# A change to a kernel

A Trainium2 kernel in Tile. Each change is traced through the code before it is run; then its result is given, and at the end why.

## The inputs

From the reference program:

~~~python
D_MODEL = 1024
BATCH = 1
SEQ = 256
DEPTH = 2
DEC_BATCH = 8
DEC_SEQ = 4
PAST_LEN = 2048
PAGE_SIZE = 128
EPS = 1e-6
N_MEM = 256
D_FF = 2816
DN_HEADS = 4
DN_DK = 128
DN_DV = 128
DN_CONV = 4
DN_CHUNK = 64
DN_QK_W = DN_HEADS * DN_DK
DN_V_W = DN_HEADS * DN_DV
DN_CONV_W = 2 * DN_QK_W + DN_V_W
SC_WIDTH = 512
SC_CONV = 3
MLA_HEADS = 8
MLA_Q_RANK = 256
MLA_KV_RANK = 256
MLA_NOPE = 64
MLA_ROPE = 32
MLA_V = 64
MLA_QK_HD = MLA_NOPE + MLA_ROPE
ROPE_THETA = 10000.0
Q_BLOCK = 128
MEM_HEADS = 4
MEM_HD = 128
MEM_W = MEM_HEADS * MEM_HD
N_BRANCH = 4
IN_SIZES = (DN_CONV_W, DN_V_W, DN_HEADS, DN_HEADS, SC_WIDTH, SC_WIDTH, SC_WIDTH,
            MLA_Q_RANK, MLA_KV_RANK, MLA_ROPE, MEM_W, N_BRANCH * D_MODEL)
N_IN = (DN_CONV_W + DN_V_W + 2 * DN_HEADS + 3 * SC_WIDTH + MLA_Q_RANK + MLA_KV_RANK
        + MLA_ROPE + MEM_W + N_BRANCH * D_MODEL)
kernel_name = 'hybrid_deltanet_conv_mla_memory_macaron_step'
F32 = jnp.float32
~~~

The reference program's inputs, by name, type and shape:

~~~text
x_prompt: float32 [1, 256, 1024]
x_sample: float32 [8, 4, 1024]
state_dn_S: float32 [2, 8, 4, 128, 128]
state_dn_conv: float32 [2, 8, 3, 1536]
state_sc_conv: float32 [2, 8, 2, 512]
cache_mla_ckv: float32 [2, 160, 128, 256]
cache_mla_krope: float32 [2, 160, 128, 32]
cache_mem_k: float32 [2, 8, 256, 4, 128]
cache_mem_v: float32 [2, 8, 256, 4, 128]
page_table: int32 [8, 16]
mem_prompt: float32 [1, 256, 1024]
ffn1_norm: float32 [2, 1024]
ffn1_w_gu: float32 [2, 1024, 5632]
ffn1_w_down: float32 [2, 2816, 1024]
mix_norm: float32 [2, 1024]
w_in: float32 [2, 1024, 8744]
dn_conv_w: float32 [2, 4, 1536]
dn_A_log: float32 [2, 4]
dn_dt_bias: float32 [2, 4]
dn_norm: float32 [2, 128]
dn_w_out: float32 [2, 512, 1024]
sc_conv_w: float32 [2, 3, 512]
sc_w_out: float32 [2, 512, 1024]
mla_q_norm_a: float32 [2, 256]
mla_w_q_b: float32 [2, 256, 768]
mla_kv_norm_a: float32 [2, 256]
mla_w_kv_b: float32 [2, 256, 1024]
mla_q_norm: float32 [2, 96]
mla_k_norm: float32 [2, 96]
mla_w_out: float32 [2, 512, 1024]
mem_norm: float32 [2, 1024]
mem_w_kv: float32 [2, 1024, 1024]
mem_q_norm: float32 [2, 128]
mem_k_norm: float32 [2, 128]
mem_w_out: float32 [2, 512, 1024]
w_o: float32 [2, 1024, 1024]
ffn2_norm: float32 [2, 1024]
ffn2_w_gu: float32 [2, 1024, 5632]
ffn2_w_down: float32 [2, 2816, 1024]
~~~

## The kernel

This version passes the check below. Parts that the changes do not touch are left out, as marked.

~~~python
import numpy as np
import concourse.bass as bass
import concourse.tile as tile
from concourse import mybir
F32 = mybir.dt.float32
F32R = mybir.dt.float32r
BF16 = mybir.dt.bfloat16
I32 = mybir.dt.int32
AF = mybir.ActivationFunctionType
ALU = mybir.AluOpType
AX = mybir.AxisListType
PSUM = bass.MemoryType.PSUM
D, KD = 1024, 8
NFF = 22
TP, NB, TS = 256, 8, 4
NS = NB * TS
T = TP + NS
NH = 4
MH = 8
NPG = 16
EPS = 1e-6
BIG = 1.0e30
NCONV = 3 + TP + NB * 7
NSC = 2 + TP + NB * 6
RAW, SUB = 1024, 512
CONST_PARTS = [
    ("ident", 128), ("ones96", 128), ("ut64", 128), ("bo64", 128), ("ut4", 128), ("bo4", 128),
    ("newm", 32), ("repk", 128), ("repq", 128),
    ("blk4", 4), ("i32s", 32), ("bmp", 8), ("hm", 4), ("sel", 2), ("cs", T), ("kt", T), ("iota", 1), ("iota32", 1),
]
PAR_PARTS = [
    ("g_f1", 8), ("g_mix", 8), ("g_f2", 8), ("g_mem", 8), ("cw", 48), ("scw", 12), ("dng", 1), ("alog", 10),
    ("dtb", 10), ("qna", 2), ("kvna", 2), ("gq", 1), ("gk", 1), ("mqn", 1), ("mkn", 1),
]
def offsets(parts):
    out, n = {}, 0
    for name, w in parts:
        out[name] = (n, w)
        n += w
    return out, n
MASK_PARTS = [("lv", 768), ("bm", 256), ("mg64", 128), ("mg4", 128), ("causal", 256)]
CO, NCST = offsets(CONST_PARTS)
MO, NMSK = offsets(MASK_PARTS)
PO, NPAR = offsets(PAR_PARTS)
STEP_KEYS = {"mk": "memk", "di": "dnp", "mq": "mqp", "ml": "mlp"}
OUT_KEYS = {0: "dnout", 1: "scout", 2: "mlaout", 3: "memout"}
def weave(a, b, every=1):
    b = list(b)
    out = []
    for i, t in enumerate(a):
        out += t
        if i % every == every - 1 and b:
            out += b.pop(0)
    return out + [t for u in b for t in u]
def branch(br):
    u = [[("g", br, 0)]] + [[("g", br, m), ("y", br, m - 1)] for m in range(1, KD)]
    u[-1].append(("y", br, KD - 1))
    return u
def stage_ab():
    side = [[("mk", m)] for m in range(4)] + [[("mv",)]]
    side += [[("si", m, 0), ("si", m, 1)] if j == 0 else [("si", m, 2), ("sc", m)] for m in range(4) for j in range(2)]
    side += [[("kr",)], [("z", 0)], [("z", 1)]]
    mem = {1 + b: [("ms", b)] for b in range(NB)}
# ... lines 64 to 67 left out
    for t in range(14):
        a += [("di", t)] if t < 12 else []
        a += side.pop(0) if side and t else []
        a += [("dq", t - 3)] if 3 <= t < 11 else []
        a += [("dc", t - 2)] if t > 1 else []
        a += mem.get(t, [])
    tail = [[("mo", 2), ("mo", 3)], [("mh", 2)], [("mo", 4), ("mo", 5)], [("mh", 3)], [("mo", 6), ("mo", 7)]]
    return a + weave(side, tail)
def stage_c():
    a = [("ml", 0), ("ml", 1), ("qn",), ("ml", 2), ("ml", 3), ("kn",), ("z", 2), ("z", 3), ("g", 3, 0), ("dg",)]
    chain = [[("q", h), ("q", h + 1)] + [("qh", h - 2), ("qh", h - 1)] * (h > 0) for h in range(0, MH, 2)]
    chain += [[("kw",), ("qh", 6), ("qh", 7)], [("k", 0), ("k", 1), ("kh", 0), ("kh", 1)]]
    chain += [[("kh", 2), ("kh", 3), ("k", 2), ("k", 3)], [("kh", h) for h in range(4, MH)] + [("sp",)]]
    for h0 in (0, 4):
        chain += [[("a", h0)], [("b", h0, 0)], [("b", h0, 2)]]
    fill = branch(3)[1:] + branch(1)
    return a + weave(chain, fill)
# ... lines 85 to 102 left out
STAGE_AB, STAGE_C, STAGE_D = stage_ab(), stage_c(), stage_d()
def stream_plan():
    p = []
    def mats(key, ms, K=KD):
        for m in ms:
            p.extend((key, k, m) for k in range(K))
    def ffn(a, b):
        for j in range(NFF):
            mats(a, (j, NFF + j))
        mats(b, range(KD), NFF)
# ... lines 113 to 140 left out
class Stream:
    def __init__(self, nc, raw_pool, split_pool, dram, plan, ahead=3, raw_ahead=3):
        self.nc, self.rp, self.sp, self.dram, self.plan = nc, raw_pool, split_pool, dram, plan
        self.pos = self.n_sub = self.n_raw = 0
        self.ahead, self.raw_ahead = ahead, raw_ahead
        self.raw, self.sub = {}, {}
        self.total_raw = dram.shape[0]
    def load(self, upto):
        while self.n_raw < min(upto, self.total_raw):
            t = self.rp.tile([128, RAW], F32, tag="raw", name="wraw")
            self.nc.sync.dma_start(t, self.dram[self.n_raw])
            self.raw[self.n_raw] = t
            self.n_raw += 1
    def split(self, upto):
        nc = self.nc
        per = RAW // SUB
        while self.n_sub < min(upto, per * self.total_raw):
# ... lines 158 to 160 left out
            h = self.sp.tile([128, SUB], F32R, tag="wh", name="wh")
            lo = self.sp.tile([128, SUB], F32R, tag="wl", name="wl")
# ... lines 163 to 169 left out
    def take(self, key, k, m, n=1):
        want = self.plan[self.pos % len(self.plan)]
        assert want == (key, k, m), (want, key, k, m)
        s, c = divmod(self.pos, SUB // 128)
        assert (c + n) * 128 <= SUB
        self.split(s + 1 + self.ahead)
        self.pos += n
        h, lo = self.sub[s]
        return h[:, c * 128:(c + n) * 128], lo[:, c * 128:(c + n) * 128]
def program(tc, I, O):
    nc = tc.nc
    depth = I["par"].shape[0]
    TT, STT, TS_, MMUL = nc.vector.tensor_tensor, nc.vector.scalar_tensor_tensor, nc.vector.tensor_scalar, nc.tensor.matmul
    def pool(name, side="left", space=None, bufs=1):
        kw = dict(name=name, bufs=bufs, reuse_waits="tile")
        if space is not None:
            kw["space"] = space
        else:
            kw["side"] = side
        return tc.alloc_tile_pool(**kw)
    def mk(p, shape, name, dt=F32, bufs=None):
        kw = {} if bufs is None else {"bufs": bufs}
        return p.tile(shape, dt, tag=name, name=name, **kw)
    base = pool("base")
# ... lines 194 to 200 left out
    def M(name):
        o, w = MO[name]
        return msk[:, o:o + w]
    def C(name, a=None, b=None):
        o, w = CO[name]
        return cst[:, o + (a or 0):o + (w if b is None else b)]
    ident = C("ident")
    ones, eps = mk(base, [128, 128], "ones"), mk(base, [128, 2], "eps")
    nc.gpsimd.memset(ones, 1.0)
    nc.gpsimd.memset(eps[:, 0:1], EPS)
    nc.gpsimd.memset(eps[:, 1:2], 128 * EPS)
    eps_of = {EPS: 0, 128 * EPS: 1}
    x = mk(base, [128, KD, T], "x")
    W = Stream(nc, wraw, wsp, I["w"], stream_plan())
    def bc(ap, n):
        return ap.unsqueeze(len(ap.shape)).to_broadcast(list(ap.shape) + [n])
    def bcm(ap, n):
        s = list(ap.shape)
        return ap.unsqueeze(1).to_broadcast([s[0], n] + s[1:])
    def ax(shape, name="axp"):
        return psa.tile(shape, F32, tag="ax", name=name)
    def acc_bank(shape):
        return psb.tile(shape, F32, tag="acc", name="accp")
    def mul(out, a, b):
        TT(out=out, in0=a, in1=b, op=ALU.mult)
    def add(out, a, b):
        TT(out=out, in0=a, in1=b, op=ALU.add)
    def act(out, in_, f, **kw):
        nc.scalar.activation(out=out, in_=in_, func=f, **kw)
    def rsqrt(out, in_, scale, e, tmp):
        act(tmp, in_, AF.Ln, scale=scale, bias=eps[:in_.shape[0], eps_of[e]:eps_of[e] + 1])
        act(out, tmp, AF.Exp, scale=-0.5)
    def sigmoid_(t, in_):
        act(t, in_, AF.Exp, scale=-1.0)
        TS_(out=t, in0=t, scalar1=1.0e18, scalar2=None, op0=ALU.min)
        act(t, t, AF.Ln, bias=1.0)
        act(t, t, AF.Exp, scale=-1.0)
    def split(hi, lo, src):
        nc.scalar.copy(hi, src)
        TT(out=lo, in0=src, in1=hi.bitcast(F32), op=ALU.subtract)
    def mm3(ps, wh, wl, xh, xl, first, last):
        MMUL(ps, wh, xh, start=first, stop=False)
        MMUL(ps, wh, xl, start=False, stop=False)
        MMUL(ps, wl, xh, start=False, stop=last)
    def proj(key, m, K, xh, xl, n=T):
        ps = psm.tile([128, n], F32, tag="mm", name="mmps")
        for k in range(K):
            wh, wl = W.take(key, k, m)
            mm3(ps, wh, wl, xh[:, k, :], xl[:, k, :], k == 0, k == K - 1)
        return ps
    par_t = {}
    def load_par(l):
        if l < depth and l not in par_t:
            par_t[l] = mk(base, [128, NPAR], "par", bufs=2)
            nc.sync.dma_start(par_t[l], I["par"][l])
    def P(l, name, a=None, b=None):
        o, w = PO[name]
        return par_t[l][:, o + (a or 0):o + (w if b is None else b)]
    class Norm:
        def __init__(self, l, gain):
            self.l, self.g = l, gain
            self.hi = mk(base, [128, KD, T], "xh", F32R)
            self.lo = mk(base, [128, KD, T], "xl", F32R)
            self.acc = mk(base, [128, T], "nacc")
        def tile(self, m):
            g = P(self.l, self.g, m, m + 1)
            act(self.hi[:, m, :], x[:, m, :], AF.Copy, scale=g)
            STT(out=self.lo[:, m, :], in0=x[:, m, :], scalar=g, in1=self.hi[:, m, :].bitcast(F32),
                op0=ALU.mult, op1=ALU.subtract)
            if m == 0:
                act(self.acc, x[:, m, :], AF.Square)
            else:
                sq = mk(base, [128, T], "nsq", bufs=2)
                act(sq, x[:, m, :], AF.Square)
                add(self.acc, self.acc, sq)
        def finish(self):
            ps = ax([128, T])
            MMUL(ps, ones, self.acc, start=True, stop=True)
            t = mk(base, [128, T], "nsq", bufs=2)
            self.r = mk(base, [128, T], "nr", bufs=2)
            rsqrt(self.r, ps, 1.0 / D, EPS, t)
            return self
    def ffn(n, ka, kb, nxt):
# ... lines 284 to 298 left out
        for m in range(KD):
            ps = proj(kb, m, NFF, ah, al)
            STT(out=x[:, m, :], in0=ps, scalar=0.5, in1=x[:, m, :], op0=ALU.mult, op1=ALU.add)
            if nxt is not None:
                nxt.tile(m)
# ... lines 304 to 306 left out
    def mix(l, n, nxt):
# ... lines 308 to 312 left out
        pr, ss = slice(0, TP), slice(TP, T)
        def s288(name="t", bufs=4):
            return mk(mp, [128, T], name, bufs=bufs)
        def bo_pair(branch):
            bos[branch] = (mk(mp, [128, 4, T], "boh", F32R, bufs=2), mk(mp, [128, 4, T], "bol", F32R, bufs=2))
        def bo_put(branch, src, h, sl):
            hi, lo = bos[branch]
            split(hi[:, h, sl], lo[:, h, sl], src)
        def ppl(ps):
            return ps[:, :TP], ps[:, TP:T].rearrange("p (b t) -> p b t", t=TS)
        def small(p, name, w, bufs=2, parts=128):
            return mk(p, [parts, w], name, bufs=bufs)
        def rms(dst, src, gain, scale, eps, sq, t2):
            act(sq, src, AF.Square)
            ps = ax([128, sq.shape[1]])
            MMUL(ps, ones, sq, start=True, stop=True)
            rsqrt(sq, ps, scale, eps, t2)
            STT(out=dst, in0=src, scalar=gain, in1=sq, op0=ALU.mult, op1=ALU.mult)
        def gate(branch, m):
            g = gates_[branch, m] = s288("gt", 3)
            mul(g, proj("gate", branch * KD + m, KD, n.hi, n.lo), r)
            sigmoid_(g, g)
        def merge(branch, m):
            py = proj(OUT_KEYS[branch], m, 4, *bos[branch])
            g = gates_.pop((branch, m))
            if m not in started:
                started.add(m)
                mul(merged[:, m, :], py, g)
            else:
                mul(g, py, g)
                nc.gpsimd.tensor_tensor(out=merged[:, m, :], in0=merged[:, m, :], in1=g, op=ALU.add)
        def run(steps, handlers):
            for t in steps:
                handlers[t[0]](*t[1:])
        H = {"g": gate, "y": merge}
        dn = pool("dn", side="right")
        qk = mk(dn, [128, 2, NH, T], "qk")
# ... lines 350 to 366 left out
        bm = M("bm").rearrange("p (b j) -> p b j", b=NB)
# ... lines 368 to 393 left out
        def mem_k(m):
            mul(mK[:, m, :], proj("memk", m, KD, mh, ml, 256), rm)
            rms(mK[:, m, :], mK[:, m, :], P(l, "mkn"), 1.0 / 128, EPS, s288()[:, 0:256], s288()[:, 0:256])
            if m == 3:
                nc.sync.dma_start(O["mem_k"][l], mK)
        def mem_v():
            pv = [ax([128, 512]) for _ in range(2)]
            for k in range(KD):
                wh, wl = W.take("memv", k, 0, 4)
                for mt in range(2):
                    sl = slice(mt * 128, (mt + 1) * 128)
                    mm3(pv[mt], mh[:, k, sl], ml[:, k, sl], wh, wl, k == 0, k == KD - 1)
            for mt in range(2):
                act(mV[:, mt, :], pv[mt], AF.Copy, scale=rmt[:, mt:mt + 1])
            nc.sync.dma_start(O["mem_v"][l], mV)
            mw.release()
# ... lines 410 to 438 left out
        def dn_norm(m):
            g, i = divmod(m, 4)
            dst, sq = qk[:, 1 - g, i, :], held.pop(("sq", m))
            ps = ax([128, T])
            MMUL(ps, ones, sq, start=True, stop=True)
            rsqrt(sq, ps, 128.0 if g == 0 else 1.0, 128 * EPS if g == 0 else EPS, s288())
            mul(dst, dst, sq)
        def kr_in():
            mul(kab, proj("krab", 0, KD, n.hi, n.lo), r)
        def mem_q(m):
            mul(mq[:, m, :], proj("mqp", m, KD, n.hi, n.lo), r)
            rms(mq[:, m, :], mq[:, m, :], P(l, "mqn"), 1.0, 128 * EPS, s288(), s288())
# ... lines 451 to 472 left out
        def mem_scores(b):
            if b == 0:
                held["pss"] = acc_bank([128, 256])
            kc = mk(me, [128, NH, 256], "kc", bufs=2)
            nc.sync.dma_start(kc, I["mem_k"][l, b])
            qm = mk(me, [128, NH, NS], "qm", bufs=2)
            mul(qm, mq[:, :, TP:T], bcm(bm[:, b, :], NH))
            for h in range(NH):
                MMUL(held["pss"][32 * h:32 * h + 32, :], qm[:, h, :], kc[:, h, :], start=b == 0, stop=b == NB - 1)
# ... lines 482 to 536 left out
        def sc_conv(m):
            ub, t = held.pop(("ub", m)), held.pop(("sb", m))
            y = mk(sc, [128, NSC], "scy", bufs=2)
            TS_(out=y[:, :NO2], in0=ub[:, 0:NO2], scalar1=P(l, "scw", m, m + 1), scalar2=None, op0=ALU.mult)
            for j in range(1, 3):
                STT(out=y[:, :NO2], in0=ub[:, j:j + NO2], scalar=P(l, "scw", 4 * j + m, 4 * j + m + 1),
                    in1=y[:, :NO2], op0=ALU.mult, op1=ALU.add)
            ta, tb = ppl(t)
            nc.gpsimd.tensor_tensor(out=ta, in0=y[:, :TP], in1=ta, op=ALU.mult)
            nc.gpsimd.tensor_tensor(out=tb, in0=y[:, 2 + TP:].rearrange("p (b t) -> p b t", t=6)[:, :, :TS], in1=tb,
                                    op=ALU.mult)
            bo_put(1, t, m, slice(0, T))
        def z_in(m):
            mul(zs[:, m, :], proj("dnp", 12 + m, KD, n.hi, n.lo), r)
            e = s288()
            sigmoid_(e, zs[:, m, :])
            mul(zs[:, m, :], zs[:, m, :], e)
# ... lines 554 to 585 left out
        V = mk(pp, [128, 2, 512], "V")
        def mla_in(m):
            mul((cq, ckv)[m // 2][:, m % 2, :], proj("mlp", m, KD, n.hi, n.lo), r)
        def norm256(x_, gain, hi, lo):
            ps = ax([128, T])
            for k in range(2):
                sq = s288()
                act(sq, x_[:, k, :], AF.Square)
                MMUL(ps, ones, sq, start=k == 0, stop=k == 1)
            t, t2 = s288(), s288()
            rsqrt(t, ps, 1.0 / 256, EPS, t2)
            for k in range(2):
                STT(out=x_[:, k, :], in0=x_[:, k, :], scalar=P(l, gain, k, k + 1), in1=t, op0=ALU.mult,
                    op1=ALU.mult)
            split(hi, lo, x_)
        def q_norm():
            norm256(cq, "qna", cqh, cql)
        def kv_norm():
            norm256(ckv, "kvna", ckh, ckl)
            nc.sync.dma_start(O["ckv"][l], ckv)
            t = s288()
            mul(t, kab, C("kt"))
            ps = ax([128, T])
            MMUL(ps, C("repk"), t, start=True, stop=True)
            nc.scalar.copy(krr, ps)
            nc.sync.dma_start(O["krope"][l], krr[0:32, :])
        def head_norm(sq):
            p2, t2 = ax([128, T]), mk(pp, [128, T], "ht", bufs=2)
            MMUL(p2, C("ones96"), sq, start=True, stop=True)
            rsqrt(sq, p2, 1.0 / 96, EPS, t2)
        def q_head(h):
            ps = proj("qb", h, 2, cqh, cql)
            held["q", h] = mk(pp, [128, T], "hs", bufs=4)
            act(held["q", h], ps, AF.Square)
            nc.vector.tensor_copy(qp[:, h, :], ps)
        def q_head_norm(h):
            sq = held.pop(("q", h))
            head_norm(sq)
            STT(out=qp[:, h, :], in0=qp[:, h, :], scalar=gqk, in1=sq, op0=ALU.mult, op1=ALU.mult)
            nc.gpsimd.tensor_tensor(out=qp[:, h, :], in0=qp[:, h, :], in1=C("cs"), op=ALU.mult)
# ... lines 626 to 639 left out
        def k_pair(hp):
            ps = psm.tile([128, T], F32, tag="mm", name="mmps")
            c0 = 16 + (hp % 2) * 128
            for k in range(2):
                mm3(ps, mvh[:, k, hp // 2, c0:c0 + 128], mvl[:, k, hp // 2, c0:c0 + 128], ckh[:, k, :], ckl[:, k, :],
                    k == 0, k == 1)
            for i in range(2):
                nc.scalar.copy(kk_[0:64, 2 * hp + i, :], ps[64 * i:64 * i + 64, :])
            for h in (2 * hp, 2 * hp + 1):
                held["k", h] = mk(pp, [128, T], "hs", bufs=4)
                act(held["k", h], kk_[:, h, :], AF.Square)
        def k_head_norm(h):
            sq = held.pop(("k", h))
            head_norm(sq)
            mul(kk_[:, h, :], kk_[:, h, :], sq)
# ... lines 655 to 675 left out
        def softmax_rows(ps, nh, w):
            sm_ = mk(pp, [128, nh, w], "psm", bufs=2)
            add(sm_, ps, bcm(M("causal")[:, 256 - w:256], nh))
            mxx, rs = small(pp, "pmx", 4), small(pp, "prs", 4)
            nc.vector.tensor_reduce(out=mxx[:, :nh], in_=sm_, axis=AX.X, op=ALU.max)
            TS_(out=mxx[:, :nh], in0=mxx[:, :nh], scalar1=-1.0, scalar2=None, op0=ALU.mult)
            for i in range(nh):
                act(sm_[:, i, :], sm_[:, i, :], AF.Exp, bias=mxx[:, i:i + 1], accum_out=rs[:, i:i + 1])
            nc.vector.reciprocal(rs[:, :nh], rs[:, :nh])
            mul(sm_, sm_, bc(rs[:, :nh], w))
            return sm_
        def attn_first(h0):
            if 2 not in bos:
                bo_pair(2)
            ps = ax([128, 4, 128])
            for i in range(4):
                MMUL(ps[:, i, :], qp[:, h0 + i, 0:128], kk_[:, h0 + i, 0:128], start=True, stop=True)
            s0 = softmax_rows(ps, 4, 128)
            p0 = ax([128, 4, 128])
            for i in range(4):
                nc.tensor.transpose(p0[:, i, :], s0[:, i, :], ident)
            held["pt0"], held["pt1"] = mk(pp, [128, 4, 256], "pT0"), mk(pp, [128, 4, 128], "pT1")
            nc.scalar.copy(held["pt0"][:, :, 0:128], p0)
        def attn_second(h0, i0):
            pt0, pt1 = held["pt0"], held["pt1"]
            ps = ax([128, 2, 256])
# ... lines 702 to 718 left out
        gc, egc, ekd, be = (mk(gp, [128, w], nm) for nm, w in (("gc", 20), ("egc", 10), ("ekd", 10), ("be", 10)))
        def dn_gates():
            gs = mk(gp, [128, 10, 2], "gs")
            nc.vector.memset(gs, 0.0)
            for tt in range(2):
                ps = ax([128, 128])
                nc.tensor.transpose(ps, kab[:, tt * 128:(tt + 1) * 128], ident)
                nc.vector.tensor_copy(gs[:, tt * 4:(tt + 1) * 4, :].rearrange("p h c -> p c h"),
                                      ps[:, 64:128].rearrange("p (c j) -> p c j", j=32)[:, :, 0:4])
            abm = mk(gp, [128, NH, NS], "abm")
            mul(abm, bcm(kab[:, TP:T], NH), bc(C("hm"), NS))
            ps = ax([128, 2])
            MMUL(ps, abm.rearrange("p h j -> p (h j)"), C("sel"), start=True, stop=True)
# ... lines 732 to 734 left out
            TS_(out=mx, in0=ap_, scalar1=0.0, scalar2=None, op0=ALU.max)
            STT(out=na, in0=ap_, scalar=-1.0, in1=ap_, op0=ALU.mult, op1=ALU.min)
            act(z, na, AF.Exp)
            TS_(out=s1, in0=z, scalar1=2.0, scalar2=None, op0=ALU.add)
# ... lines 739 to 742 left out
            for c in (13, 11, 9, 7, 5, 3):
                STT(out=pl, in0=pl, scalar=1.0 / c, in1=s2, op0=ALU.add, op1=ALU.mult)
            STT(out=pl, in0=pl, scalar=1.0, in1=s1, op0=ALU.add, op1=ALU.mult)
            STT(out=pl, in0=pl, scalar=2.0, in1=mx, op0=ALU.mult, op1=ALU.add)
            act(g_, P(l, "alog"), AF.Exp)
            STT(out=g_, in0=pl, scalar=-1.0, in1=g_, op0=ALU.mult, op1=ALU.mult)
            act(be, gs[:, :, 1], AF.Exp, scale=-1.0)
            TS_(out=be, in0=be, scalar1=1.0e30, scalar2=1.0, op0=ALU.min, op1=ALU.add)
            nc.vector.reciprocal(be, be)
            ps = ax([128, 20])
            MMUL(ps[:, 0:8], C("ut64"), g_[:, 0:8], start=True, stop=True)
            MMUL(ps[:, 8:10], C("ut4"), g_[:, 8:10], start=True, stop=True)
            MMUL(ps[:, 10:18], C("bo64"), g_[:, 0:8], start=True, stop=True)
            MMUL(ps[:, 18:20], C("bo4"), g_[:, 8:10], start=True, stop=True)
            nc.vector.tensor_copy(gc, ps)
            act(egc, gc[:, 0:10], AF.Exp)
            TT(out=ekd, in0=gc[:, 10:20], in1=gc[:, 0:10], op=ALU.subtract)
            act(ekd, ekd, AF.Exp)
        run(STAGE_C, {**H, "ml": mla_in, "qn": q_norm, "kn": kv_norm, "q": q_head, "kw": kv_weights, "k": k_pair, "qh": q_head_norm, "kh": k_head_norm,
                      "sp": sample_parts, "a": attn_first, "b": attn_second, "z": z_in, "dg": dn_gates})
        pp.release()
        sa = pool("samp")
        lv = M("lv").rearrange("p (s j) -> p s j", s=6)
        def blocks(cp, nh, kAP, rhsAP, vAP, i0, mg, levels, o):
            def t3(name, bufs=1):
                return mk(cp, [128, nh, 128], name, bufs=bufs)
            R = ax([128, nh, 128])
            for h in range(nh):
                MMUL(R[:, h, :], gc[:, i0 + h:i0 + h + 1].to_broadcast([128, 128]), ident, start=True, stop=True)
            gam = t3("ba")
            for h in range(nh):
                STT(out=gam[:, h, :], in0=R[:, h, :], scalar=gc[:, i0 + h:i0 + h + 1], in1=mg, op0=ALU.subtract,
                    op1=ALU.add)
            act(gam, gam, AF.Exp)
            eR = o["eR"] = t3("bb")
            act(eR, R, AF.Exp)
            yield
            aqk = o["aqk"] = t3("bc")
            BT = t3("bd")
            for h0 in range(0, nh, 2):
                k2 = min(2, nh)
                ps = ax([128, k2, 2, 128])
                for h in range(k2):
                    MMUL(ps[:, h].rearrange("p c j -> p (c j)"), kAP(h0 + h), rhsAP(h0 + h), start=True, stop=True)
                for h in range(k2):
                    STT(out=BT[:, h0 + h, :], in0=ps[:, h, 0, :], scalar=be[:, i0 + h0 + h:i0 + h0 + h + 1],
                        in1=gam[:, h0 + h, :], op0=ALU.mult, op1=ALU.mult)
                mul(aqk[:, h0:h0 + k2, :], ps[:, :, 1, :], gam[:, h0:h0 + k2, :])
                yield
            idb = bcm(ident, nh)
            Tm = t3("bf")
            U = o["U"] = t3("bg")
            for s in range(levels):
                N = t3("be", 2)
                (nc.vector if s == 0 else nc.gpsimd).tensor_tensor(out=N, in0=BT, in1=bcm(lv[:, s, :], nh), op=ALU.mult)
                P1p = ax([128, nh, 128])
                for h in range(nh):
                    MMUL(P1p[:, h, :], N[:, h, :], ident if s == 0 else Tm[:, h, :], start=True, stop=True)
                if s == 0:
                    TT(out=Tm, in0=idb, in1=P1p, op=ALU.subtract)
                    TT(out=U, in0=idb, in1=N, op=ALU.subtract)
                    yield
                    continue
                P1 = t3("bh")
                nc.scalar.copy(P1, P1p)
                yield
                if s < levels - 1:
                    Z = ax([128, nh, 128])
                    for h in range(nh):
                        MMUL(Z[:, h, :], U[:, h, :], P1[:, h, :], start=True, stop=True)
                    TT(out=Tm, in0=Tm, in1=Z, op=ALU.subtract)
                Zt = ax([128, nh, 128])
                for h in range(nh):
                    MMUL(Zt[:, h, :], P1[:, h, :], U[:, h, :], start=True, stop=True)
                TT(out=U, in0=U, in1=Zt, op=ALU.subtract)
                yield
            ps = ax([128, nh, 128])
            for h in range(nh):
                nc.tensor.transpose(ps[:, h, :], kAP(h), ident)
            kg, kd = t3("be", 2), t3("bd")
            o["kd"] = kd
            mul(kg, ps, bc(egc[:, i0:i0 + nh], 128))
            mul(kd, ps, bc(ekd[:, i0:i0 + nh], 128))
            yield
            ps = ax([128, nh, 128])
            for h in range(nh):
                nc.tensor.transpose(ps[:, h, :], vAP(h), ident)
            vt = o["vt"] = t3("bf")
            nc.scalar.copy(vt, ps)
            yield
            ps = ax([128, nh, 128])
            for h in range(nh):
                MMUL(ps[:, h, :], kg[:, h, :], U[:, h, :], start=True, stop=True)
            nW = o["nW"] = t3("bh")
            act(nW, ps, AF.Copy, scale=-1.0)
            yield
        def delta():
            cp = pool("core", side="right")
            S = mk(cp, [128, NH, 128], "S")
            for tt in range(2):
                tk = slice(tt * 128, (tt + 1) * 128)
                o = {}
                yield from blocks(cp, NH, lambda h: qk[:, 0, h, tk], lambda h: qk[:, :, h, tk],
                                  lambda h: vf[:, h, tk], 4 * tt, M("mg64"), 6, o)
                mul(qk[:, 1, :, tk], qk[:, 1, :, tk], o["eR"])
                vn = mk(cp, [128, NH, 128], "ba")
                for rr in range(2):
                    first = tt == 0 and rr == 0
                    sl = slice(64 * rr, 64 * rr + 64)
                    tok = slice(tt * 128 + 64 * rr, tt * 128 + 64 * rr + 64)
                    pv_ = ax([128, NH, 128])
                    for h in range(NH):
                        MMUL(pv_[sl, h, :], o["U"][sl, h, sl], o["vt"][sl, h, :], start=True, stop=first)
                        if not first:
                            MMUL(pv_[sl, h, :], o["nW"][:, h, sl], S[:, h, :], start=False, stop=True)
                    mul(vn[sl], pv_[sl], bc(be[sl, 4 * tt:4 * tt + 4], 128))
                    yield
                    po = ax([128, NH, 64])
                    for h in range(NH):
                        if not first:
                            MMUL(po[:, h, :], S[:, h, :], qk[:, 1, h, tok], start=True, stop=False)
                        MMUL(po[:, h, :], vn[sl, h, :], o["aqk"][sl, h, sl], start=first, stop=True)
                    nc.scalar.copy(vf[:, :, tok], po)
                    pS = ax([128, NH, 128])
                    for h in range(NH):
                        MMUL(pS[:, h, :], o["kd"][sl, h, :], vn[sl, h, :], start=True, stop=True)
                    if first:
                        nc.scalar.copy(S, pS)
                    else:
                        e = 64 * rr + 63
                        for h in range(NH):
                            STT(out=S[:, h, :], in0=S[:, h, :], scalar=o["eR"][:, h, e:e + 1], in1=pS[:, h, :],
                                op0=ALU.mult, op1=ALU.add)
                    yield
            nc.sync.dma_start(O["p_S"][l], S)
            cp.release()
            cp = pool("cores", side="right")
            ksm, vsm = mk(cp, [128, NH, NS], "ksm"), mk(cp, [128, NH, NS], "vsm")
            nc.gpsimd.tensor_copy(ksm, qk[:, 0, :, ss])
            nc.gpsimd.tensor_copy(vsm, vf[:, :, ss])
            ksf, vsf = ksm.rearrange("p h j -> p (h j)"), vsm.rearrange("p h j -> p (h j)")
            o = {}
            yield from blocks(cp, 1, lambda h: ksf, lambda h: qk[:, :, :, ss], lambda h: vsf, 8, M("mg4"), 2, o)
            eRs = o["eR"][:, 0, :]
            wq = mk(cp, [128, NH * NB, 2, TS], "wq")
            nc.vector.tensor_copy(wq[:, :, 0, :], o["nW"].rearrange("p o (g t) -> p (o g) t", t=TS))
            mul(wq[:, :, 1, :].rearrange("p (h b) t -> p h b t", h=NH),
                qk[:, 1, :, ss].rearrange("p h (b t) -> p h b t", t=TS),
                eRs.rearrange("p (h b t) -> p h b t", h=NH, t=TS))
            uT = mk(cp, [128, NH * NB, TS], "uT")
            ps = ax([128, 128])
            MMUL(ps, o["vt"][:, 0, :], o["U"][:, 0, :], start=True, stop=True)
            nc.scalar.copy(uT.rearrange("p g t -> p (g t)"), ps)
            yield
            ws = mk(cp, [128, NH * NB, TS], "ws")
            vns = mk(cp, [128, 128], "vns")
            for h in range(NH):
                S0 = mk(cp, [128, NB, 128], "S0", bufs=2)
                nc.sync.dma_start(S0, I["dn_S"][l, h])
                gs_ = slice(h * NB, (h + 1) * NB)
                rows = slice(32 * h, 32 * h + 32)
                pws = ax([128, NB, 2, TS])
                for b in range(NB):
                    MMUL(pws[:, b].rearrange("p c t -> p (c t)"), S0[:, b, :],
                         wq[:, h * NB + b].rearrange("p c t -> p (c t)"), start=True, stop=True)
                add(uT[:, gs_, :], uT[:, gs_, :], pws[:, :, 0, :])
                nc.scalar.copy(ws[:, gs_, :], pws[:, :, 1, :])
                yield
                pvn = ax([128, 128])
                MMUL(pvn[rows, :], uT[:, gs_, :].rearrange("p g t -> p (g t)"), ident, start=True, stop=True)
                act(vns[rows, :], pvn[rows, :], AF.Copy, scale=be[rows, 8:9])
                yield
                po = ax([128, NS])
                MMUL(po, vns[rows, :], o["aqk"][rows, 0, rows], start=True, stop=True)
                add(vf[:, h, ss], po, ws[:, gs_, :].rearrange("p b t -> p (b t)"))
                for q in range(2):
                    vx = mk(cp, [128, 4, 128], "vx", bufs=2)
                    mul(vx[rows], bcm(vns[rows, :], 4), bc(C("bmp")[rows, 4 * q:4 * q + 4], 128))
                    pS = ax([128, 4, 128])
                    MMUL(pS.rearrange("p b j -> p (b j)"), o["kd"][rows, 0, :], vx[rows].rearrange("p b j -> p (b j)"),
                         start=True, stop=True)
                    for i in range(4):
                        b = 4 * q + i
                        e = h * NS + b * TS + TS - 1
                        STT(out=S0[:, b, :], in0=S0[:, b, :], scalar=eRs[:, e:e + 1], in1=pS[:, i, :],
                            op0=ALU.mult, op1=ALU.add)
                    yield
                nc.sync.dma_start(O["s_S"][l, h], S0)
            bo_pair(0)
            for h in range(NH):
                sq = s288()
                rms(sq, vf[:, h, :], P(l, "dng"), 1.0 / 128, EPS, sq, s288())
                mul(sq, sq, zs[:, h, :])
                bo_put(0, sq, h, slice(0, T))
                yield
            cp.release()
            gp.release()
            dn.release()
        core = delta()
        def dn_step(k=1):
            for _ in range(k):
                if next(core, 0) == 0:
                    break
        def gather(dst, src, ix):
            nc.gpsimd.indirect_dma_start(out=dst, out_offset=None, in_=src,
                                         in_offset=bass.IndirectOffsetOnAxis(ap=ix, axis=0))
        def page_start(b):
            q0 = 0 if b % 2 == 0 else 272
            qsrc = qe[:, :, :, b * TS:(b + 1) * TS].rearrange("p r (a h) t -> p (r a) h t", a=2)
            hv = mvh[:, :, :, q0:q0 + 16].rearrange("p r a (h t) -> p (r a) h t", t=TS)
            lo = mvl[:, :, :, q0:q0 + 16].rearrange("p r a (h t) -> p (r a) h t", t=TS)
            split(hv, lo, qsrc)
            qbd = mk(sa, [128, 4, 32], "qbd", bufs=2)
            mul(qbd, bcm(qr[:, b].rearrange("p h t -> p (h t)"), 4), bc(C("blk4"), 32))
            st[b] = (mk(sa, [128, NPG, 32], "s", bufs=2), mk(sa, [128, NPG, MH], "ssum", bufs=2),
                     mk(sa, [128, NPG], "kr2", bufs=2), qbd)
        def pages(b, i):
# ... lines 960 to 976 left out
            for j in range(2):
                pg = i * 2 + j
                sq = mk(sa, [128, 2, 256], "sq", bufs=2)
                for a in range(2):
                    ps = psm.tile([128, 272], F32, tag="mm", name="pgps")
# ... lines 982 to 1024 left out
        def load_page(dst, pg):
            ld, (page,) = nc.values_load_multi_w_load_instructions(
                pti[0:1, pg:pg + 1], engines=[mybir.EngineType.SP], min_val=0, max_val=n_phys - 1)
            if len(loads) > 3:
                tc.add_manual_dep(ld[0].ins, loads[-4].ins.name, mybir.DependencyInfo(
                    mybir.DependencyClass.NoSync, mybir.DependencyReason.DATA), reason="registers")
            loads.append(nc.sync.dma_start(dst, I["cn"][l, bass.ds(page, 1), :, :].rearrange("o p c -> (o p) c")))
# ... lines 1032 to 1061 left out
        def gate8(m):
            if m == 0:
                held["sgp"] = pool("sg8", side="right")
                held["sg"] = mk(held["sgp"], [128, KD, T], "sg")
            g = gates_[2, m] = held["sg"][:, m, :]
            mul(g, proj("gate", 2 * KD + m, KD, n.hi, n.lo), r)
            sigmoid_(g, g)
        def mla_out():
            po = ax([128, 4, NS])
            for h in range(MH):
                rsl = slice(64 * (h % 2), 64 * (h % 2) + 64)
                for rt in range(2):
                    MMUL(po[rsl, h // 2, :], wuv[:, rt, h * 64:(h + 1) * 64], pcT[:, rt, h, :], start=rt == 0,
                         stop=rt == 1)
            bo_put(2, po, slice(0, 4), ss)
# ... lines 1077 to 1086 left out
        for m in range(KD):
            ps = psm.tile([128, T], F32, tag="mm", name="mmps")
# ... lines 1089 to 1093 left out
            nxt.tile(m)
# ... lines 1095 to 1102 left out
    for m in range(KD):
        n.tile(m)
# ... lines 1105 to 1107 left out
    pti = mk(base, [128, NB * NPG], "pti", I32)
    nc.sync.dma_start(pti, I["pt"].rearrange("(o n) -> o n", o=1).to_broadcast([128, NB * NPG]))
    pt4 = mk(base, [128, NB * 4], "pt4")
    pt4t = mk(base, [128, NB * 4, 4], "xs")
    TT(out=pt4t, in0=pti.rearrange("p (q j) -> p q j", j=4), in1=C("blk4").unsqueeze(1).to_broadcast([128, NB * 4, 4]),
       op=ALU.mult)
    nc.vector.tensor_reduce(out=pt4, in_=pt4t, axis=AX.X, op=ALU.add)
    n.finish()
    for l in range(depth):
# ... lines 1117 to 1122 left out
        n3.finish()
        n = Norm(l + 1, "g_f1") if l + 1 < depth else None
        ffn(n3, "gu2", "down2", n)
        if n is not None:
            n.finish()
    for p in (psb, psa, psm, wsp, wraw, base):
        p.release()
def constants():
    c = {k: np.zeros((128, w), np.float32) for k, w in CONST_PARTS + MASK_PARTS}
    i = np.arange(128)
    r, q = i[:, None], i[None, :]
    c["ident"][:] = np.eye(128)
    c["ones96"][:96] = 1
    for n in (64, 4):
        same = r // n == q // n
        c[f"ut{n}"][:] = same & (r <= q)
        c[f"bo{n}"][:] = same
        c[f"mg{n}"][:] = np.where(same & (r <= q), 0.0, -BIG)
    for s in range(6):
        w = 1 << s
        m = (r // (2 * w) == q // (2 * w)) & ((r // w) % 2 == 0) & ((q // w) % 2 == 1)
        c["lv"][:, s * 128:(s + 1) * 128] = m
    c["causal"][:, 128:] = np.where(q <= r, 0.0, -BIG)
    j = np.arange(NS)
    kb, kt = np.divmod(j[:, None], TS)
    qb, qt = np.divmod(j[None, :], TS)
    c["newm"][:NS] = np.where((kb == qb) & (kt <= qt), 0.0, -BIG)
    c["repk"][:64] = (r[:64] % 32) == (q % 32)
    c["repq"][64:] = (r[64:] % 32) == (q % 32)
    c["blk4"][:] = (i[:, None] // 32) == np.arange(4)
    c["i32s"][:] = (i[:, None] % 32) == j
    c["bm"][:] = ((j // TS)[None, :] == np.arange(NB)[:, None]).reshape(1, -1)
    c["bmp"][:] = ((i[:, None] % 32) // TS) == np.arange(NB)
    for h in range(NH):
        c["hm"][64 + h, h] = c["hm"][96 + h, h] = 1
    c["sel"][64:68, 0] = 1
    c["sel"][96:100, 1] = 1
    pos = np.concatenate([np.arange(TP), np.tile(NPG * 128 + np.arange(TS), NB)]).astype(np.float32)
    inv = np.float32(10000.0) ** (-np.arange(16, dtype=np.float32) / np.float32(16))
    ang = (pos[None, :] * inv[:, None]).astype(np.float32)
    cos, sin = np.cos(ang), np.sin(ang)
# ... lines 1164 to 1169 left out
    import ml_dtypes
    masks = np.concatenate([c[k] for k, _ in MASK_PARTS], 1).astype(ml_dtypes.bfloat16)
    return np.concatenate([c[k] for k, _ in CONST_PARTS], 1), masks
def layout(a):
    depth = a["ffn1_norm"].shape[0]
    f = {}
    def fm(v):
        v = v.reshape(-1, v.shape[-1]).T
        return v.reshape(v.shape[0] // 128, 128, -1).transpose(1, 0, 2)
# ... lines 1179 to 1186 left out
    for l in range(depth):
# ... lines 1188 to 1210 left out
        for k, v in (("alog", "dn_A_log"), ("dtb", "dn_dt_bias")):
            p[k][:, 0:8] = np.tile(a[v][l], 2)
# ... lines 1213 to 1215 left out
        par.append(np.concatenate([p[k] for k, _ in PAR_PARTS], 1))
# ... lines 1217 to 1237 left out
def out_shapes(depth):
    return dict(y=(128, KD, T), dn_conv=(depth, 128, 12, 27), sc_conv=(depth, 128, 4, 18), mem_k=(depth, 128, NH, 256),
                mem_v=(depth, 128, 2, 512), p_S=(depth, 128, NH, 128), s_S=(depth, NH, 128, NB, 128),
                krope=(depth, 32, T), ckv=(depth, 128, 2, T))
# ... lines 1242 to 1255 left out
    return tuple(np.ascontiguousarray(v) for v in res)
def kernel(**inputs):
# ... lines 1258 to 1262 left out
    I = {k: nc.dram_tensor(f"in_{k}", v.shape, mybir.dt.from_np(v.dtype), kind="ExternalInput").ap()
         for k, v in a.items()}
    O = {k: nc.dram_tensor(f"out_{k}", s, F32, kind="ExternalOutput").ap() for k, s in out_shapes(depth).items()}
# ... lines 1266 to 1270 left out
~~~

## The check

Each version is built for the chip and then run in the instruction-level simulator with its race detector on. The run must end, and the outputs must be finite and agree with the reference within bounds. A version can fail by a data race, a semaphore race, a deadlock, NaN or inf, wrong values, a read of memory that it has not written, or a refusal by the build. The simulator fills memory that was never written with NaN and refuses most reads of bytes that still belong to an earlier tile. Tile gives a tile its slot at its first write; tiles of one tag take their slots in the order in which the code first writes them, while other ready work may be reordered; a deadlock over slots is found when the kernel is built. The race detector takes semaphore waits and drains, with what follows from them, as order. Queue order serves between TensorE's matmuls and transposes, except in the row-tile case below; on another engine it does not order a compute instruction's write after an earlier compute instruction's read, whatever the distance. It also counts as data races, when nothing orders them, two engines on one PSUM bank and 32-partition quadrant, reads included; two matmuls from different row tiles of one tiling mode into one bank and quadrant; and two Pool instructions in which different Q7 cores both read or both write the same 16 partitions, the cores being counted from each operand's start partition. A wait on an engine's compute instruction covers its earlier compute instructions. Most reads of SBUF or PSUM bytes last written under another tensor's name are refused, padding included.

## Change 1, to the kernel above

~~~diff
--- before.py
+++ after.py
@@ -24,7 +24,7 @@
 NSC = 2 + TP + NB * 6
 RAW, SUB = 1024, 512
 CONST_PARTS = [
-    ("ident", 128), ("ones96", 128), ("ut64", 128), ("bo64", 128), ("ut4", 128), ("bo4", 128),
+    ("ident", 128), ("identc", 64), ("ones96", 128), ("ut64", 128), ("bo64", 128), ("ut4", 128), ("bo4", 128),
     ("newm", 32), ("repk", 128), ("repq", 128),
     ("blk4", 4), ("i32s", 32), ("bmp", 8), ("hm", 4), ("sel", 2), ("cs", T), ("kt", T), ("iota", 1), ("iota32", 1),
 ]
@@ -38,7 +38,7 @@
         out[name] = (n, w)
         n += w
     return out, n
-MASK_PARTS = [("lv", 768), ("bm", 256), ("mg64", 128), ("mg4", 128), ("causal", 256)]
+MASK_PARTS = [("lv", 384), ("bm", 256), ("mg64", 64), ("mg4", 64), ("causal", 256)]
 CO, NCST = offsets(CONST_PARTS)
 MO, NMSK = offsets(MASK_PARTS)
 PO, NPAR = offsets(PAR_PARTS)
@@ -204,7 +204,7 @@
     def C(name, a=None, b=None):
         o, w = CO[name]
         return cst[:, o + (a or 0):o + (w if b is None else b)]
-    ident = C("ident")
+    ident, identc = C("ident"), C("identc")
     ones, eps = mk(base, [128, 128], "ones"), mk(base, [128, 2], "eps")
     nc.gpsimd.memset(ones, 1.0)
     nc.gpsimd.memset(eps[:, 0:1], EPS)
@@ -763,63 +763,67 @@
         pp.release()
         sa = pool("samp")
         lv = M("lv").rearrange("p (s j) -> p s j", s=6)
+        halves = (slice(0, 64), slice(64, 128))
         def blocks(cp, nh, kAP, rhsAP, vAP, i0, mg, levels, o):
-            def t3(name, bufs=1):
-                return mk(cp, [128, nh, 128], name, bufs=bufs)
-            R = ax([128, nh, 128])
+            def t3(name, w=64, bufs=1):
+                return mk(cp, [128, nh, w], name, bufs=bufs)
+            def chunks(dst, lhs, rhs):
+                for h in range(nh):
+                    for sl in halves:
+                        MMUL(dst[sl, h, :], lhs[sl, h, :], rhs[sl, :] if rhs is identc else rhs[sl, h, :], start=True,
+                             stop=True)
+            R, Rc = ax([128, nh, 128]), ax([128, nh, 64])
             for h in range(nh):
-                MMUL(R[:, h, :], gc[:, i0 + h:i0 + h + 1].to_broadcast([128, 128]), ident, start=True, stop=True)
-            gam = t3("ba")
+                col = gc[:, i0 + h:i0 + h + 1]
+                MMUL(R[:, h, :], col.to_broadcast([128, 128]), ident, start=True, stop=True)
+                for sl in halves:
+                    MMUL(Rc[sl, h, :], col[sl].to_broadcast([64, 64]), identc[sl, :], start=True, stop=True)
+            gam = t3("p1")
             for h in range(nh):
-                STT(out=gam[:, h, :], in0=R[:, h, :], scalar=gc[:, i0 + h:i0 + h + 1], in1=mg, op0=ALU.subtract,
+                STT(out=gam[:, h, :], in0=Rc[:, h, :], scalar=gc[:, i0 + h:i0 + h + 1], in1=mg, op0=ALU.subtract,
                     op1=ALU.add)
             act(gam, gam, AF.Exp)
-            eR = o["eR"] = t3("bb")
+            eR = o["eR"] = t3("bb", 128)
             act(eR, R, AF.Exp)
             yield
             aqk = o["aqk"] = t3("bc")
-            BT = t3("bd")
-            for h0 in range(0, nh, 2):
-                k2 = min(2, nh)
-                ps = ax([128, k2, 2, 128])
-                for h in range(k2):
-                    MMUL(ps[:, h].rearrange("p c j -> p (c j)"), kAP(h0 + h), rhsAP(h0 + h), start=True, stop=True)
-                for h in range(k2):
-                    STT(out=BT[:, h0 + h, :], in0=ps[:, h, 0, :], scalar=be[:, i0 + h0 + h:i0 + h0 + h + 1],
-                        in1=gam[:, h0 + h, :], op0=ALU.mult, op1=ALU.mult)
-                mul(aqk[:, h0:h0 + k2, :], ps[:, :, 1, :], gam[:, h0:h0 + k2, :])
-                yield
-            idb = bcm(ident, nh)
-            Tm = t3("bf")
+            BT = t3("bt")
+            ps = ax([128, nh, 2, 64])
+            for h in range(nh):
+                for sl in halves:
+                    MMUL(ps[sl, h].rearrange("p c j -> p (c j)"), kAP(h, sl), rhsAP(h, sl), start=True, stop=True)
+            for h in range(nh):
+                STT(out=BT[:, h, :], in0=ps[:, h, 0, :], scalar=be[:, i0 + h:i0 + h + 1], in1=gam[:, h, :],
+                    op0=ALU.mult, op1=ALU.mult)
+            mul(aqk, ps[:, :, 1, :], gam)
+            yield
+            idb = bcm(identc, nh)
+            Tm = t3("tm")
             U = o["U"] = t3("bg")
             for s in range(levels):
-                N = t3("be", 2)
+                N = t3("bn", bufs=2)
                 (nc.vector if s == 0 else nc.gpsimd).tensor_tensor(out=N, in0=BT, in1=bcm(lv[:, s, :], nh), op=ALU.mult)
-                P1p = ax([128, nh, 128])
-                for h in range(nh):
-                    MMUL(P1p[:, h, :], N[:, h, :], ident if s == 0 else Tm[:, h, :], start=True, stop=True)
+                P1p = ax([128, nh, 64])
+                chunks(P1p, N, identc if s == 0 else Tm)
                 if s == 0:
                     TT(out=Tm, in0=idb, in1=P1p, op=ALU.subtract)
                     TT(out=U, in0=idb, in1=N, op=ALU.subtract)
                     yield
                     continue
-                P1 = t3("bh")
+                P1 = t3("p1")
                 nc.scalar.copy(P1, P1p)
                 yield
+                Zt = ax([128, 2, nh, 64])
                 if s < levels - 1:
-                    Z = ax([128, nh, 128])
-                    for h in range(nh):
-                        MMUL(Z[:, h, :], U[:, h, :], P1[:, h, :], start=True, stop=True)
-                    TT(out=Tm, in0=Tm, in1=Z, op=ALU.subtract)
-                Zt = ax([128, nh, 128])
-                for h in range(nh):
-                    MMUL(Zt[:, h, :], P1[:, h, :], U[:, h, :], start=True, stop=True)
-                TT(out=U, in0=U, in1=Zt, op=ALU.subtract)
+                    chunks(Zt[:, 0], U, P1)
+                    TT(out=Tm, in0=Tm, in1=Zt[:, 0], op=ALU.subtract)
+                chunks(Zt[:, 1], P1, U)
+                TT(out=U, in0=U, in1=Zt[:, 1], op=ALU.subtract)
                 yield
             ps = ax([128, nh, 128])
             for h in range(nh):
-                nc.tensor.transpose(ps[:, h, :], kAP(h), ident)
-            kg, kd = t3("be", 2), t3("bd")
+                nc.tensor.transpose(ps[:, h, :], kAP(h, slice(0, 128)), ident)
+            kg, kd = t3("be", 128), t3("bd", 128)
             o["kd"] = kd
             mul(kg, ps, bc(egc[:, i0:i0 + nh], 128))
             mul(kd, ps, bc(ekd[:, i0:i0 + nh], 128))
@@ -827,14 +831,15 @@
             ps = ax([128, nh, 128])
             for h in range(nh):
                 nc.tensor.transpose(ps[:, h, :], vAP(h), ident)
-            vt = o["vt"] = t3("bf")
+            vt = o["vt"] = t3("bf", 128)
             nc.scalar.copy(vt, ps)
             yield
-            ps = ax([128, nh, 128])
-            for h in range(nh):
-                MMUL(ps[:, h, :], kg[:, h, :], U[:, h, :], start=True, stop=True)
-            nW = o["nW"] = t3("bh")
-            act(nW, ps, AF.Copy, scale=-1.0)
+            nW = o["nW"] = t3("bh", 128)
+            for sl in halves:
+                ps = ax([128, nh, 64])
+                for h in range(nh):
+                    MMUL(ps[:, h, :], kg[sl, h, :], U[sl, h, :], start=True, stop=True)
+                act(nW[:, :, sl], ps, AF.Copy, scale=-1.0)
             yield
         def delta():
             cp = pool("core", side="right")
@@ -842,17 +847,19 @@
             for tt in range(2):
                 tk = slice(tt * 128, (tt + 1) * 128)
                 o = {}
-                yield from blocks(cp, NH, lambda h: qk[:, 0, h, tk], lambda h: qk[:, :, h, tk],
+                t0 = tt * 128
+                yield from blocks(cp, NH, lambda h, sl: qk[:, 0, h, t0 + sl.start:t0 + sl.stop],
+                                  lambda h, sl: qk[:, :, h, t0 + sl.start:t0 + sl.stop],
                                   lambda h: vf[:, h, tk], 4 * tt, M("mg64"), 6, o)
                 mul(qk[:, 1, :, tk], qk[:, 1, :, tk], o["eR"])
-                vn = mk(cp, [128, NH, 128], "ba")
+                vn = mk(cp, [128, NH, 128], "be")
                 for rr in range(2):
                     first = tt == 0 and rr == 0
                     sl = slice(64 * rr, 64 * rr + 64)
                     tok = slice(tt * 128 + 64 * rr, tt * 128 + 64 * rr + 64)
                     pv_ = ax([128, NH, 128])
                     for h in range(NH):
-                        MMUL(pv_[sl, h, :], o["U"][sl, h, sl], o["vt"][sl, h, :], start=True, stop=first)
+                        MMUL(pv_[sl, h, :], o["U"][sl, h, :], o["vt"][sl, h, :], start=True, stop=first)
                         if not first:
                             MMUL(pv_[sl, h, :], o["nW"][:, h, sl], S[:, h, :], start=False, stop=True)
                     mul(vn[sl], pv_[sl], bc(be[sl, 4 * tt:4 * tt + 4], 128))
@@ -861,7 +868,7 @@
                     for h in range(NH):
                         if not first:
                             MMUL(po[:, h, :], S[:, h, :], qk[:, 1, h, tok], start=True, stop=False)
-                        MMUL(po[:, h, :], vn[sl, h, :], o["aqk"][sl, h, sl], start=first, stop=True)
+                        MMUL(po[:, h, :], vn[sl, h, :], o["aqk"][sl, h, :], start=first, stop=True)
                     nc.scalar.copy(vf[:, :, tok], po)
                     pS = ax([128, NH, 128])
                     for h in range(NH):
@@ -882,7 +889,8 @@
             nc.gpsimd.tensor_copy(vsm, vf[:, :, ss])
             ksf, vsf = ksm.rearrange("p h j -> p (h j)"), vsm.rearrange("p h j -> p (h j)")
             o = {}
-            yield from blocks(cp, 1, lambda h: ksf, lambda h: qk[:, :, :, ss], lambda h: vsf, 8, M("mg4"), 2, o)
+            yield from blocks(cp, 1, lambda h, sl: ksf[:, sl],
+                              lambda h, sl: qk[:, :, sl.start // NS:sl.stop // NS, ss], lambda h: vsf, 8, M("mg4"), 2, o)
             eRs = o["eR"][:, 0, :]
             wq = mk(cp, [128, NH * NB, 2, TS], "wq")
             nc.vector.tensor_copy(wq[:, :, 0, :], o["nW"].rearrange("p o (g t) -> p (o g) t", t=TS))
@@ -890,9 +898,10 @@
                 qk[:, 1, :, ss].rearrange("p h (b t) -> p h b t", t=TS),
                 eRs.rearrange("p (h b t) -> p h b t", h=NH, t=TS))
             uT = mk(cp, [128, NH * NB, TS], "uT")
-            ps = ax([128, 128])
-            MMUL(ps, o["vt"][:, 0, :], o["U"][:, 0, :], start=True, stop=True)
-            nc.scalar.copy(uT.rearrange("p g t -> p (g t)"), ps)
+            for sl in halves:
+                ps = ax([128, 64])
+                MMUL(ps, o["vt"][sl, 0, :], o["U"][sl, 0, :], start=True, stop=True)
+                nc.scalar.copy(uT.rearrange("p g t -> p (g t)")[:, sl], ps)
             yield
             ws = mk(cp, [128, NH * NB, TS], "ws")
             vns = mk(cp, [128, 128], "vns")
@@ -913,7 +922,8 @@
                 act(vns[rows, :], pvn[rows, :], AF.Copy, scale=be[rows, 8:9])
                 yield
                 po = ax([128, NS])
-                MMUL(po, vns[rows, :], o["aqk"][rows, 0, rows], start=True, stop=True)
+                cols = slice(32 * (h % 2), 32 * (h % 2) + 32)
+                MMUL(po, vns[rows, :], o["aqk"][rows, 0, cols], start=True, stop=True)
                 add(vf[:, h, ss], po, ws[:, gs_, :].rearrange("p b t -> p (b t)"))
                 for q in range(2):
                     vx = mk(cp, [128, 4, 128], "vx", bufs=2)
@@ -1137,11 +1147,15 @@
         same = r // n == q // n
         c[f"ut{n}"][:] = same & (r <= q)
         c[f"bo{n}"][:] = same
-        c[f"mg{n}"][:] = np.where(same & (r <= q), 0.0, -BIG)
+    r, q = r % 64, np.arange(64)[None, :]
+    c["identc"][:] = r == q
+    for n in (64, 4):
+        c[f"mg{n}"][:] = np.where((r // n == q // n) & (r <= q), 0.0, -BIG)
     for s in range(6):
         w = 1 << s
         m = (r // (2 * w) == q // (2 * w)) & ((r // w) % 2 == 0) & ((q // w) % 2 == 1)
-        c["lv"][:, s * 128:(s + 1) * 128] = m
+        c["lv"][:, s * 64:(s + 1) * 64] = m
+    r, q = i[:, None], i[None, :]
     c["causal"][:, 128:] = np.where(q <= r, 0.0, -BIG)
     j = np.arange(NS)
     kb, kt = np.divmod(j[:, None], TS)
~~~

### Trace

1. Hunks in order.
- CONST_PARTS: `identc` (64 columns) is added and later offsets in `cst` shift.
- MASK_PARTS: `lv` goes 768→384, `mg64` and `mg4` go 128→64.
- `identc = C("identc")`.
- `blocks`: `t3` is 64 wide by default; `chunks` issues matmuls per half; a new PSUM tile `Rc` [128,nh,64] joins `R`; one `ps` [128,nh,2,64] replaces the head pairs; `P1p` is [128,nh,64]; `Z` and `Zt` merge into one PSUM tile `Zt` [128,2,nh,64]; new tags p1, bt, tm, bn; `kg` tag "be" drops to one buffer.
- `nW`: one PSUM tile per half, copied to `nW[:, :, sl]`.
- `delta`: lambdas take `sl`; `vn` moves from tag "ba" to "be"; `U` and `aqk` are read as `[sl, h, :]`.
- Sample part: new lambdas, `uT` per half, `aqk[rows, 0, cols]`.
- `constants`: `identc`, `mg`, `lv` are built on `r % 64` against 64 columns; `r, q` are restored.

2. Constants. NMSK = 384+256+64+64+256 = 1024; `lv` rearranged with s=6 gives j=64, matching `BT` [128,nh,64]. Level 5 has w=32, 2w=64, so each old mask was block diagonal in 64. Row 70 becomes 6: `mg64` allows q≥6, the old columns 70..127. `mg4` row 70 allows q 6,7, the old 70,71. `causal`, `repk` and `repq` follow the restored `r, q`. The allocation of `cst` and `msk` is left out.

3. `Rc`. `Rc[p,h,j] = sum_k col[k]·identc[k,j]` over k in the half = gc[64·half+j], the diagonal block of `R`. Half 0 has operands at partition 0 and output at partition 0, tile (0,0). Half 1 has operands at 64 and output at 64, tile (64,64). Do the two row tiles meet in one bank? They share the bank, but half 0 writes quadrants 0,1 and half 1 writes quadrants 2,3; the check counts only the same bank and quadrant. `R` is read only by ScalarE and `Rc` only by VectorE, in separate live tiles. The STT has one PSUM tensor input, with `mg` and the scalar `gc` both starting at partition 0.

4. The score tile. `kAP(h, sl)` is [128,64] on all partitions, `rhsAP` is [128,2,64] = 128 elements, and the output `ps[sl,h]` is [64,128]. These are column tiles of the same rows. The tile holds 4·2·64·4 = 2048 bytes, one bank. All matmuls have `start=True, stop=True`, so a cleared bit harms nothing. In the sample call sl=64:128 gives heads 2:4, that is [128,2,2,32] = 128 elements in the order c, h, j, which matches `ksf[:, 64:128]`. Both halves are written before the STT reads.

5. `chunks` and `Zt`. For h=0 the pair is (0,0) into partitions 0..63, then (64,64) into 64..127; h=1..3 repeat this. Each quadrant of a tile sees a single row tile. `Zt` is 2·4·64·4 = 2048 bytes. At s=1 TensorE writes `Zt[:,0]`, VectorE reads it, and TensorE then writes `Zt[:,1]` in the same bank and quadrants. Is that a collision? Both accesses lie in one Tile tensor, and Tile serializes any same-bank pair of two engines within a tensor, so the second `chunks` waits on the subtraction. At s=5 only `Zt[:,1]` is written and read. `Tm` is not needed after that.

6. Tags. "p1" with one buffer: `gam` is last read by `mul(aqk, ...)`, before the first `P1` write at s=1. Each `P1` is last read by its own `chunks`, before the next copy. "bn" keeps two buffers. "be" with one buffer: `kg` is last read by the `nW` matmuls, and `vn` is first written after them, by `mul(vn[sl], ...)`. `vn[0:64]` is written and read at rr=0, `vn[64:128]` at rr=1; no read covers an unwritten half. At tt=1 `kg` waits for the `pS` matmuls of tt=0, rr=1, which come earlier in the code. No cycle forms. In fp32 columns per head, leaving out `S`, the pool held 9 slots of 128 = 1152; it now holds p1, bc, bt, tm, bg, 2×bn = 448 plus bb, be, bd, bf, bh = 640, total 1088, so space shrinks.

7. PSUM slots. `R` and `Rc` are two live "ax" tiles. `mem_v` holds `pv = [ax([128, 512]) for _ in range(2)]`, both written in every k trip, so the tag has at least two slots. Both tiles are fully read before the `yield`. The exact count is left out.

8. `nW` halves. Half 0: `kg[0:64,h]` is [64,128], `U[0:64,h]` is [64,64], output [128,64] on all four quadrants, row tile 0. Half 1 uses row tile 64 on all four quadrants too. Can the two meet in one bank? Each trip calls `ps = ax([128, nh, 64])`, and two live tiles never share a bank. If the second gets the slot of the first, its write waits for `act(nW[:, :, sl], ps, ...)`, which itself waited for the half-0 matmuls. Values: the old `U` was block diagonal, so column j of a half summed only over that half's rows; `nW[:, h, sl]` is unchanged. The `uT` loop has the same shape, a fresh `ax([128, 64])` per half with a ScalarE copy as reader, and columns 0:64 and 64:128 are both written before `add(uT...)`.

9. The neighbours in `pv_`. At tt=0, rr=1, `U[64:128,h,:]` is a [64,64] operand, the shape `U[sl,h,sl]` had. It is followed by the 128-row `nW` matmul into the same quadrants, a different tiling mode, which the rule excludes; TensorE matmuls complete in program order, as the Trainium skill's "TensorE: Matmul & The Clock Gate" states. With `start=True` at head h clearing the bank's bits, head h−1's group is already finished. `po` takes `aqk[sl,h,:]` [64,64] into [128,64], the block the old `[sl,h,sl]` named.

10. Sample `cols`. h=0: rows 0:32, cols 0:32. h=1: rows 32:64, cols 32:64. h=2: rows 64:96, old columns 64:96, local 0:32. h=3: rows 96:128, local 32:64. These agree with `32 * (h % 2)`. With levels=2, s=1 is the last level and skips `Zt[:,0]`.

11. Recursion values. At s=0, `P1p = N^T·identc` per half = N^T of the block, and `idb` is the stacked 64-identity, so `Tm` and `U` are the diagonal blocks of the old ones. Products of block-diagonal matrices stay block diagonal, so every level reproduces the old blocks. Before masking, `Rc − gc` plus −1e30 still gives exp = 0; the dropped off-diagonal entries were zeros. The Pool multiply has all operands at partition 0, so each core stays on its own 16 partitions.

12. Weighing. No fault follows from the printed lines. The riskiest new accesses are the row tiles 0 and 64. In `chunks` and `Rc` they are kept apart by `dst[sl, h, :]`, which puts them on disjoint quadrants; in `nW` and `uT` by the fresh `ax` tile inside `for sl in halves`. Next comes the shared `Zt` bank, ordered by Tile's bank tracking. A remaining possibility is a refusal of the four-dimensional `rhsAP` slice or the [64,64] broadcast operand; the Trainium skill does not forbid either. The version should pass.

Verdict before the run: it passes the check (chance of passing: 80 in 100).

### Result

The version passed the check.

## Why change 1 passed

A near version failed with a data race:

~~~text
PsumBankConflict: PSUM bank conflict (core 0): PE WRITE(axp_7383) and the earlier PE WRITE(axp_7383) both use PSUM bank 6, partitions 0-31, and nothing orders them: the earlier instruction is PE instruction #3888 and engine PE is only synchronized with PE instructions through #3863. PSUM collision: two Tensor Engine matmuls from different row tiles (stationary operands at SBUF partitions 0 and 64, tiling mode 64x128) write the same PSUM bank quadrant (partitions 0-127 and 0-127) without ordering. The PE array runs different row tiles of one tiling mode concurrently; on trn2 this is NRT error 1004 (PSUM_COLLISION) at 4 or more fp32 columns per matmul and silently wrong sums at 1-2 columns.
[cut]
~~~

From that version to this one:

~~~diff
--- before.py
+++ after.py
@@ -835,10 +835,10 @@
             nc.scalar.copy(vt, ps)
             yield
-            ps = ax([128, nh, 128])
-            for h in range(nh):
-                for sl in halves:
-                    MMUL(ps[:, h, sl], kg[sl, h, :], U[sl, h, :], start=True, stop=True)
             nW = o["nW"] = t3("bh", 128)
-            act(nW, ps, AF.Copy, scale=-1.0)
+            for sl in halves:
+                ps = ax([128, nh, 64])
+                for h in range(nh):
+                    MMUL(ps[:, h, :], kg[sl, h, :], U[sl, h, :], start=True, stop=True)
+                act(nW[:, :, sl], ps, AF.Copy, scale=-1.0)
             yield
         def delta():
@@ -899,8 +899,8 @@
                 eRs.rearrange("p (h b t) -> p h b t", h=NH, t=TS))
             uT = mk(cp, [128, NH * NB, TS], "uT")
-            ps = ax([128, 128])
             for sl in halves:
-                MMUL(ps[:, sl], o["vt"][sl, 0, :], o["U"][sl, 0, :], start=True, stop=True)
-            nc.scalar.copy(uT.rearrange("p g t -> p (g t)"), ps)
+                ps = ax([128, 64])
+                MMUL(ps, o["vt"][sl, 0, :], o["U"][sl, 0, :], start=True, stop=True)
+                nc.scalar.copy(uT.rearrange("p g t -> p (g t)")[:, sl], ps)
             yield
             ws = mk(cp, [128, NH * NB, TS], "ws")
~~~

The change splits the 128-row contraction of the `Rc`, `chunks`, `nW` and `uT` matmuls into `halves`, so their stationary operands start at partition 0 or 64: two row tiles. The deciding rule comes from the check and is repeated in the near version's message: two matmuls from different row tiles of one tiling mode may not write one PSUM bank and quadrant unordered. The Trainium skill's "PSUM — Partial Sum Buffer" states the same collision as measured.

In `chunks` and `Rc` the output follows the operand: `dst[sl, h, :]` puts half 0 on partitions 0-63 and half 1 on 64-127, so the quadrants differ. The exposed places are `nW` and `uT`, whose stationary operands are [64,128], so every matmul writes all 128 partitions. There the guard is the tile taken inside `for sl in halves`: `ps = ax([128, nh, 64])` and `ps = ax([128, 64])`. Each half has its own tile, and a reused slot is ordered through the ScalarE copy.

The near version wrote `ps[:, h, sl]` of one tile from both halves: disjoint columns, same bank, all quadrants. Its message shows both writes in `axp_7383`, operands at partitions 0 and 64, mode 64x128. The pair is likely `nW`, which comes first in the code; `uT` had the same form, not run separately. The chip was not run.

The trace in hindsight. Step 8 decided it: `nW` and `uT` write all four quadrants from row tiles 0 and 64, and the fresh `ax` tile per half separates them, exactly the lines that differ from the failing version. Steps 3 and 5 closed the other row-tile places by quadrant. Steps 2 and 7 rested on left-out lines: the allocation of `cst` and `msk`, and the slot count of "ax". The pass settles those, the shared `Zt` bank of step 5, and the doubts of step 12 on the four-dimensional `rhsAP` slice and the [64,64] broadcast operand, for the build and the simulator only.

To carry over. When a matmul is split into 64-row halves of its contraction, check each output's partitions: halves that write disjoint quadrants may share a PSUM tile, while halves that both write all 128 partitions need separate banks (here a tile each) or a wait or an explicit drain between them, even with disjoint columns.
